# A change to a kernel

A Trainium2 kernel in Tile. Each change is traced through the code before it is run; then its result is given, and at the end why.

## The inputs

From the reference program:

~~~python
D_MODEL = 1024
BATCH = 1
SEQ = 512
DEPTH = 2
BLOCK_Q = 128
EPS = 1e-6
NEG_INF = -1e30
ROPE_THETA = 10000.0
MLA_HEADS = 8
MLA_Q_RANK = 256
MLA_KV_RANK = 128
MLA_NOPE = 64
MLA_ROPE = 32
MLA_QK = MLA_NOPE + MLA_ROPE
MLA_V = 64
SB_HEADS = 8
SB_DIM = 64
SB_WIDTH = SB_HEADS * SB_DIM
FOX_HEADS = 16
FOX_DIM = 64
FOX_WIDTH = FOX_HEADS * FOX_DIM
D_FF = ((8 * D_MODEL // 3 + 255) // 256) * 256
EVEN_IN = MLA_Q_RANK + MLA_KV_RANK + MLA_ROPE + 3 * SB_WIDTH
EVEN_OUT = MLA_HEADS * MLA_V + SB_WIDTH
ODD_IN = 3 * FOX_WIDTH + FOX_HEADS
ODD_OUT = FOX_WIDTH
DEPTH_2 = 1
N_MEM = 256
MLSTM_HEADS = 4
MLSTM_HEAD_DIM = D_MODEL // MLSTM_HEADS
MLSTM_DIM = MLSTM_HEADS * MLSTM_HEAD_DIM
MLSTM_CHUNK = 128
CONV_WIDTH = 4
SGU_GROUPS = 8
SGU_GROUP_DIM = D_MODEL // SGU_GROUPS
SGU_DIM = SGU_GROUPS * SGU_GROUP_DIM
SGU_CHUNK = 128
N_BRANCH = 2
IN_WIDTHS = (2 * MLSTM_DIM, MLSTM_DIM, MLSTM_DIM, MLSTM_HEADS, MLSTM_HEADS, SGU_DIM, SGU_DIM, N_BRANCH * D_MODEL)
def setup_inputs(seed=0):
    out = dict(first_inputs(seed))
    for name, value in second_inputs(seed + 1).items():
        if name != "x":
            out[name + "_2"] = value
    return out
def setup_inputs(seed=0):
    import zlib
    import numpy as np
    out = dict(_drawn_inputs(seed))
    spreads = {}
    factors = {'l0_mla_q_a_norm': 3.482,
     'l0_mla_q_norm': 2.677,
     'l0_mla_k_norm': 2.927,
     'norm_mix_g_2': 4.083,
     'b_gate_2': 8.0,
     'conv_b_2': 35.214,
     'mh_norm_g_2': 8.0,
     'sgu_norm_g_2': 5.923,
     'b_s_2': 5.2,
     'norm_x_g_2': 8.0,
     'norm_mem_g_2': 8.0,
     'norm_moe_g_2': 3.078,
     'b_rg_2': 29.988,
     'b_re_2': 19.912,
     'norm_f_g_2': 7.947}
    for name, (base, spread) in spreads.items():
        noise = np.random.default_rng([zlib.crc32(name.encode()), seed]).standard_normal(out[name].shape)
        drawn = base * np.exp(spread * noise) if base else spread * noise
        out[name] = __import__('jax').numpy.asarray(drawn.astype(out[name].dtype))
    for name, factor in factors.items():
        out[name] = (out[name] * factor).astype(out[name].dtype)
    return out
~~~

## The kernel

This version passes the check below. Parts that the changes do not touch are left out, as marked.

~~~python
from contextlib import ExitStack
import concourse.bass as bass
import concourse.tile as tile
from concourse import mybir
F32 = mybir.dt.float32
F32R = mybir.dt.float32r
BF = mybir.dt.bfloat16
I32 = mybir.dt.int32
U32 = mybir.dt.uint32
AF = mybir.ActivationFunctionType
ALU = mybir.AluOpType
AX = mybir.AxisListType
PSUM = bass.MemoryType.PSUM
D = 1024
# ... lines 15 to 22 left out
class K:
    def __init__(self, ctx, tc, a, o):
# ... lines 25 to 29 left out
        self.tmp = self.wstack.enter_context(tc.tile_pool(name="tmp", bufs=2))
        self.act = self.wstack.enter_context(tc.tile_pool(name="act", bufs=1))
        self.wp = self.wstack.enter_context(tc.tile_pool(name="wp", bufs=1))
        self.ps = e(tc.tile_pool(name="ps", bufs=4, space=PSUM))
# ... lines 34 to 39 left out
        self.ident = c.tile([128, 128], F32, name="ident")
# ... lines 41 to 50 left out
    def at(self):
        return self.pa.tile([128, 512], F32, name="at", tag="at")
    def mm(self):
        return self.ps.tile([128, 512], F32, name="mm", tag="mm")
# ... lines 55 to 88 left out
        mt(ps, ahi, bhi, start=start, stop=False)
        mt(ps, ahi, blo, start=False, stop=False)
        mt(ps, alo, bhi, start=False, stop=stop)
# ... lines 92 to 96 left out
        ps = [None] * nj
# ... lines 98 to 110 left out
    def ts_steps(self, src, nk, C, hT, evac, nt=4, first=False, last=False, whole=False, bank=None):
        ps = [None] * nt
# ... lines 113 to 121 left out
        for size in sizes:
            group = [kk for _ in range(size) for kk in next(pieces)]
            for t in range(nt):
                if group[0][0] == 0:
                    ps[t] = (bank or self.mm)()
                for k, hi, lo in group:
                    ah, al = hT(k)
                    sl = slice(t * 128, (t + 1) * 128)
# ... lines 130 to 135 left out
    def rstd(self, out, ss, n, act=False):
        nc = self.nc
        w = ss.shape[-1]
        P = ss.shape[0]
# ... lines 140 to 157 left out
    def bcast(self, src, n, name, pool=None, tag=None, eng=None, bufs=1):
        t = (pool or self.tmp).tile([128, n], F32, name=name, tag=tag or name, bufs=bufs)
        (eng or self.nc.gpsimd).dma_start(t[:], bass.AP(tensor=src.tensor, offset=src.offset, ap=[[0, 128], [1, n]]))
        return t
    def norm_tile(self, src, gb, n=D, act=True):
# ... lines 163 to 170 left out
    def split_out(self, ps, hi, lo):
        self.nc.scalar.copy(hi, ps)
        self.nc.vector.tensor_tensor(out=lo, in0=ps, in1=hi.bitcast(F32), op=ALU.subtract)
# ... lines 174 to 186 left out
    def norm_T(self, gb, act=True):
# ... lines 188 to 193 left out
    def ffn(self, g, wgu, wdn):
        nc = self.nc
        gb = self.bcast(g, D, "gb")
        with self.tc.tile_pool(name="ff", bufs=1) as fp:
# ... lines 198 to 209 left out
            for (b0, b1) in ((0, 6), (6, 11)):
                hs = []
                for b in range(b0, b1):
# ... lines 213 to 225 left out
                    if b == 0:
                        ps = [self.mm() for _ in range(4)]
                        for t in range(2):
                            sl = slice(t * 256, (t + 1) * 256)
# ... lines 230 to 244 left out
    def copy(self, i, out, src):
        if i % 2:
            self.nc.vector.tensor_copy(out, src)
        else:
            self.nc.scalar.copy(out, src)
# ... lines 250 to 377 left out
    def even_(self):
# ... lines 379 to 392 left out
        with ex(name="e_act", bufs=1) as ea:
# ... lines 394 to 399 left out
            with ex(name="e_pre", bufs=1) as ep:
# ... lines 401 to 430 left out
                for g in range(2):
# ... lines 432 to 445 left out
                    def ev_kv(t, ps):
# ... lines 447 to 458 left out
                        nc.gpsimd.tensor_tensor(out=x[:, :, 64:], in0=krr[:, t:t + 1, 64:].to_broadcast([128, 4, 32]), in1=ss[:, :, None].to_broadcast([128, 4, 32]), op=ALU.mult)
                        self.heads_T(x, 4, 96, mk[:, 4 * g:4 * g + 4], t)
                    ukv = self.ts_steps(a["w_ukv"][g], 1, 512, lambda k: (ckh[:, k], ckl[:, k]), ev_kv, bank=self.at)
                    if g == 0:
                        fill = self.ws_steps(a["w_sbq"], 8, 512, hT, ev_sq)
                    else:
                        fill = self.ts_steps(a["w_sbv"], 8, 512, hT, lambda t, ps: self.copy(t, sv[:, t, :], ps[:]))
# ... lines 466 to 469 left out
            with ex(name="e_at", bufs=1) as ep:
# ... lines 471 to 474 left out
                for pr in range(4):
# ... lines 476 to 482 left out
                    self.split_out(po[:], ohi[:, 4 + pr], olo[:, 4 + pr])
# ... lines 484 to 486 left out
    def odd(self):
        nc, a, tc = self.nc, self.a, self.tc
        self.table("natural_log_exp_and_others")
        hT = self.norm_T(self.bcast(a["l1_attn_norm"], D, "gb"))
        with tc.tile_pool(name="o_act", bufs=1) as oa:
            v = oa.tile([128, 4, D], F32, name="fv")
# ... lines 493 to 501 left out
            for b in range(2):
# ... lines 503 to 506 left out
                tm.append(t)
            def vproj(b, **kw):
                return self.ts_steps(a["w_fv"][b], 8, 512, hT, lambda t, ps: self.copy(t, v[:, t, b * 512:(b + 1) * 512], ps[:]), **kw)
            for _ in vproj(0, first=True):
                pass
            with tc.tile_pool(name="o_f", bufs=1) as of:
# ... lines 513 to 518 left out
                def ev_f(j, ps):
# ... lines 520 to 526 left out
                    for t in range(4):
                        nc.tensor.transpose(pt[:, t * 16:(t + 1) * 16], z[:, t * 128:(t + 1) * 128], self.ident[:16, :16])
# ... lines 529 to 536 left out
            with tc.tile_pool(name="o_at", bufs=1) as ep:
                qk = {}
                def proj(b):
                    for n in "qk":
                        qk[n, b] = ep.tile([128, 4, 512], F32, name="f" + n, tag="f" + n, bufs=2)
                    def ev(t, ps):
# ... lines 543 to 548 left out
                        nc.vector.tensor_tensor(out=x[:, :, :64], in0=p3, in1=ss[:, :, None].to_broadcast([128, 8, 64]), op=ALU.mult)
                        hs = slice(b * 4, b * 4 + 4)
                        nc.gpsimd.tensor_copy(x[:, 0:4, 64:65], dec[:, t, hs][:, :, None])
                        nc.gpsimd.tensor_copy(x[:, 4:8, 65:66], ndec[:, t, hs][:, :, None])
                        for i, (n, gg) in enumerate((("q", gq), ("k", gk))):
                            pt = self.tr()
                            for h in range(4):
                                nc.tensor.transpose(pt[:66, h * 128:(h + 1) * 128], x[:, 4 * i + h, :], self.ident[:])
# ... lines 557 to 573 left out
                for s in self.attn_steps(ep, [pair(p) for p in range(8)]):
                    next(fill, None)
                    if s % 4 == 3:
                        next(fill, None)
            self.out_proj(a["l1_w_o"], [oh1[:, k] for k in range(4)] + [oh2[:, k] for k in range(4)], [ol1[:, k] for k in range(4)] + [ol2[:, k] for k in range(4)])
    def mixer(self):
# ... lines 580 to 584 left out
        hT = self.norm_T(self.bcast(a["m_norm_mix"], D, "gb"))
        with tc.tile_pool(name="m_act", bufs=1) as ma:
            qT = ma.tile([128, 4, 8, 128], F32, name="qT")
            kT = ma.tile([128, 4, 8, 128], F32, name="kT", tag="kT")
            v = ma.tile([128, 4, 4, 257], F32, name="va", tag="va")
            vb = ma.tile([128, 4, D], F32, name="vb")
            C = ma.tile([128, 4, 2, 257], F32, name="C", tag="C")
            cols = ma.tile([128, 4, 16], F32, name="cols")
            dcol = ma.tile([128, 16], F32, name="dcol")
            cw = ma.tile([128, 16, 4], F32, name="cw")
            cb = ma.tile([128, 16], F32, name="cb")
            nsel = ma.tile([4, 4, 128], F32, name="nsel")
            G = ma.tile([4, 512], F32, name="G")
            mask_t = ma.tile([128, 128], BF, name="mask_t")
# ... lines 599 to 604 left out
            for blk in range(2):
                self.ts(a["m_w_v"][blk], 8, 512, hT, lambda t, ps: self.copy(t, v[:, t, 2 * blk:2 * blk + 2, :256], ps[:].rearrange("p (h d) -> p h d", d=256)), first=blk == 0)
            with tc.tile_pool(name="m_if", bufs=1) as mi:
# ... lines 608 to 619 left out
                sel = mi.tile([4, 4], F32, name="sel")
                ones = mi.tile([4, 128], F32, name="ones4")
# ... lines 622 to 626 left out
                g.memset(ones[:], 1.0)
                nc.vector.tensor_copy(sel[:], self.ident[:4, :4])
                nc.vector.tensor_scalar(nsel[:], sel[:, :, None].to_broadcast([4, 4, 128]), -1.0, None, op0=ALU.mult)
                def ev_if(j, ps):
# ... lines 631 to 639 left out
                    for c in range(4):
                        sl = slice(c * 128, (c + 1) * 128)
                        e = slice(c * 128 + 127, c * 128 + 128)
                        nc.vector.tensor_tensor_scan(G[:, sl], zero[:, sl], R[0:4, sl], m[:, c:c + 1], op0=ALU.add, op1=ALU.max)
                        tt(out=m[:, c + 1:c + 2], in0=b[:, e], in1=G[:, e], op=ALU.add)
                    for c in range(4):
                        sl = slice(c * 128, (c + 1) * 128)
                        e = slice(c * 128 + 127, c * 128 + 128)
                        nG = mi.tile([4, 1], F32, name="nG", tag="nG", bufs=2)
                        nc.vector.tensor_scalar(nG[:], G[:, e], -1.0, None, op0=ALU.mult)
                        nc.scalar.activation(R[32:36, sl], G[:, sl], AF.Exp, bias=m[:, c:c + 1], scale=-1.0)
                        nc.scalar.activation(R[96:100, sl], R[0:4, sl], AF.Exp, bias=nG[:])
# ... lines 652 to 655 left out
                    tt(out=dd[:], in0=dg[:, 0:1, :].to_broadcast([4, 4, 4]), in1=sel[:, :, None].to_broadcast([4, 4, 4]), op=ALU.mult)
                    pd = self.tr()
                    nc.tensor.matmul(pd[:, :16], ones[:], dd[:].rearrange("p h c -> p (h c)"), start=True, stop=True)
                    nc.vector.tensor_copy(dcol[:], pd[:, :16])
                    pt = self.tr()
                    for c in range(4):
                        nc.tensor.transpose(pt[:, c * 128:(c + 1) * 128], R[:, c * 128:(c + 1) * 128], self.ident[:])
                    nc.scalar.copy(cols[:].rearrange("p c (q h) -> p c q h", h=4), pt[:].rearrange("p (c q h) -> p c q h", q=4, h=32)[:, :, :, :4])
# ... lines 664 to 668 left out
            with mw as mp:
                def conv(dst, blk):
                    def ev(j, ps):
                        T = blk * 4 + j
                        f = T % 8
                        ac = mp.tile([128, 512], F32, name="ac", tag="ac", bufs=2)
                        nc.scalar.activation(ac[:], ps[:], AF.Identity, scale=cw[:, T, 3:4], bias=cb[:, T:T + 1])
                        for i in (1, 2, 3):
                            stt(ac[:, i:], ps[:, :512 - i], cw[:, T, 3 - i:4 - i], ac[:, i:], op0=ALU.mult, op1=ALU.add)
                        th = mp.tile([128, 512], F32, name="th", tag="th", bufs=2)
# ... lines 679 to 684 left out
                mhg = self.bcast(a["m_mh_norm"], D, "gb2", mp)
                nc.vector.tensor_scalar(mhg[:], mhg[:], 0.25, None, op0=ALU.mult)
                for c in range(4):
                    num = mp.tile([128, 4, 257], F32, name="num", tag="num", bufs=1)
                    ss = mp.tile([128, 4], F32, name="mss", tag="mss", bufs=2)
                    for h in range(4):
                        pe = self.at()
                        nc.tensor.matmul(pe[:, :128], nsel[:, h, :], G[:, c * 128:(c + 1) * 128], start=True, stop=False)
                        nc.tensor.matmul(pe[:, :128], self.identb[:], mask_t[:], start=False, stop=True)
                        E = mp.tile([128, 128], F32, name="E", tag="E", bufs=3)
                        nc.scalar.activation(E[:], pe[:, :128], AF.Exp, bias=cols[:, c, h:h + 1])
                        pS = self.at()
# ... lines 697 to 699 left out
                        pn = self.at()
                        nc.tensor.matmul(pn[:, :257], E[:], v[:, c, h, :], start=True, stop=True)
                        if c:
                            pq = self.at()
# ... lines 704 to 709 left out
                        if c < 3:
                            pk = self.tr()
                            for d in range(2):
                                nc.tensor.transpose(pk[:, d * 128:(d + 1) * 128], kT[:, c, 2 * h + d, :], self.ident[:])
                            kw = mp.tile([128, 256], F32, name="kw", tag="kw", bufs=2)
# ... lines 715 to 722 left out
                        sq = mp.tile([128, 256], F32, name="msq", tag="kw", bufs=2)
                        nc.scalar.activation(sq[:], num[:, h, :256], AF.Square, accum_out=ss[:, h:h + 1])
                    r = mp.tile([128, 4], F32, name="mr", tag="mr", bufs=2)
                    r2 = mp.tile([128, 4], F32, name="mr2", tag="mr2", bufs=2)
# ... lines 727 to 737 left out
                def gelu2(x, ps, th):
                    nc.scalar.copy(x, ps)
# ... lines 740 to 745 left out
                for blk in range(2):
                    def ev_sv(t, ps):
                        th = mp.tile([128, 512], F32, name="th", tag="th", bufs=2)
# ... lines 749 to 751 left out
                sgg = self.bcast(a["m_sgu_norm"], D, "gb")
                for t in range(4):
                    xs = vb[:, t, :]
                    sc = self.tmp.tile([128, D], F32, name="xn", tag="xn")
                    s1 = mp.tile([128, 1], F32, name="sgs", tag="sgs", bufs=2)
                    s2 = mp.tile([128, 1], F32, name="sgr", tag="sgr", bufs=2)
                    nc.scalar.activation(sc[:], xs, AF.Square, scale=0.5, accum_out=s1[:])
                    self.rstd(s2[:], s1[:], D)
                    nc.vector.tensor_scalar(s2[:], s2[:], 0.5, None, op0=ALU.mult)
                    stt(xs, xs, s2[:], sgg[:], op0=ALU.mult, op1=ALU.mult)
                wsT = mp.tile([128, 8, 128], F32, name="wsT", tag="num", bufs=1)
                bs = ma.tile([128, 8], F32, name="bsT")
# ... lines 764 to 766 left out
                mk = mp.tile([128, 128], F32, name="keep", tag="E", bufs=3)
                nc.vector.tensor_scalar(mk[:], self.jp[:], 0.0, None, op0=ALU.is_ge)
                g.tensor_tensor(out=wsT[:], in0=wsT[:], in1=mk[:, None, :].to_broadcast([128, 8, 128]), op=ALU.mult)
                for gr in range(8):
                    pm = self.at()
# ... lines 772 to 775 left out
                for blk in range(2):
                    def ev_u(t, ps):
                        th = mp.tile([128, 512], F32, name="th", tag="th", bufs=2)
                        x = mp.tile([128, 512], F32, name="ux", tag="ac", bufs=2)
# ... lines 780 to 783 left out
                def gate(w, dst, bias, after=None):
                    for blk in range(2):
                        if bias is not None:
                            gb = self.bcast(bias[blk * 512:(blk + 1) * 512], 512, *(("gb2", mp) if blk else ("gb",)))
                        def ev(t, ps):
                            th = mp.tile([128, 512], F32, name="th", tag="th", bufs=2)
                            if bias is None:
                                nc.scalar.activation(th[:], ps[:], AF.Tanh, scale=0.5)
                            else:
                                tt(out=th[:], in0=ps[:], in1=gb[:], op=ALU.add)
# ... lines 794 to 804 left out
                for blk, old in enumerate(("kT", "va")):
                    yT[blk] = ma.tile([128, 2, 4, 512], F32R, name=f"yT{blk}", tag=old)
# ... lines 807 to 811 left out
            self.cross_mem(ma.tile([128, 2, D], F32, name="mem", tag="C"))
            self.out_proj(a["m_w_out"], *[[yT[k // 4][:, i, k % 4] for k in range(8)] for i in range(2)])
    def cross_mem(self, mem):
# ... lines 815 to 821 left out
        gm = self.bcast(a["x_norm_mem"], D, "gb2", xm)
# ... lines 823 to 825 left out
    def cross(self, n1, n2, n3):
        nc, a, tc = self.nc, self.a, self.tc
        tt = nc.vector.tensor_tensor
        with tc.tile_pool(name="x_act", bufs=1) as xa:
            kT = xa.tile([128, 8, 256], F32, name="xkT")
            v = xa.tile([128, 2, D], F32, name="xv")
            qT = xa.tile([128, 8, 512], F32, name="xqT")
            mT = self.mT
            for b in range(2):
                self.ws(a["x_w_k"][b], 8, 512, mT, lambda j, ps: self.copy(j, kT[:, 4 * b + j, :], ps[:, :256]), N=256)
            for b in range(2):
                self.ts(a["x_w_v"][b], 8, 512, mT, lambda t, ps: self.copy(t, v[:, t, b * 512:(b + 1) * 512], ps[:]), nt=2)
            self.xstack.close()
            self.pieces, self.rings, self.next_piece = [], [], 0
# ... lines 840 to 842 left out
            self.ring(n1, "ring1", side="right")
            self.mark("x.q")
            hT = self.norm_T(self.bcast(a["x_norm_x"], D, "gb"))
            for b in range(2):
                self.ws(a["x_w_q"][b], 8, 512, hT, lambda j, ps: self.copy(j, qT[:, 4 * b + j, :], ps[:]))
            ohi, olo = self.new_T()
            self.mark("x.attn")
            def logits(s):
                h, i = s // 4, s % 4
                ps = self.at()
# ... lines 853 to 857 left out
                p = xa.tile([128, 256], F32, name="xp", tag="xp", bufs=5)
# ... lines 859 to 863 left out
            def values(s, p):
# ... lines 865 to 868 left out
                for m in range(2):
                    nc.tensor.transpose(pt[:, m * 128:(m + 1) * 128], p[:, m * 128:(m + 1) * 128], self.ident[:])
                pT = xa.tile([128, 256], F32, name="xpT", tag="xp", bufs=5)
                self.copy(i, pT[:], pt[:, :256])
# ... lines 873 to 875 left out
                if i == 3:
                    for d in range(2):
                        self.split_out(po[h][d][:], ohi[:, 2 * h + d], olo[:, 2 * h + d])
            po = {}
            p = [logits(0)]
            for s in range(16):
                if s < 15:
                    p.append(logits(s + 1))
                values(s, p[s])
        self.ring(n2, "ring2", side="right")
        self.out_proj(a["x_w_o"], [ohi[:, k] for k in range(8)], [olo[:, k] for k in range(8)])
    def piece(self):
# ... lines 888 to 892 left out
        for n, pool in self.rings:
# ... lines 894 to 896 left out
        t = pool.tile([128, 2, D], F32, name="ring", tag="ring", bufs=n)
# ... lines 898 to 900 left out
        self.pieces.append(t)
    def expert_regs(self, j):
        sl = lambda b: self.regs[0:1, b:b + 16][:, bass.ds(j, 1)]
        sp = [mybir.EngineType.SP]
        return (self.nc.values_load(sl(1), engines=sp, min_val=0, max_val=15),
                self.nc.values_load(sl(17), engines=sp, min_val=0, max_val=1))
# ... lines 907 to 913 left out
                s = self.a["e_w2"][bass.ds(reg[0], 1), 2 * (r - 4) + f, :, :, bass.ds(reg[1], 1), :].rearrange("a p f b c -> p (a f b) c")
                self.nc.sync.dma_start(t4[:, 2 * f:2 * f + 2], s)
    def ring(self, n, name, **kw):
        self.rings.append((n, self.ctx.enter_context(self.tc.tile_pool(name=name, bufs=1, **kw))))
        for i in range(n):
            self.piece()
    def moe(self, out):
        nc, a, tc = self.nc, self.a, self.tc
        g = nc.gpsimd
        tt = nc.vector.tensor_tensor
        stt = nc.vector.scalar_tensor_tensor
        ts = nc.vector.tensor_scalar
        red = nc.vector.tensor_reduce
        e = self.ctx.enter_context
        T, E = 64, 32
        ma = e(tc.tile_pool(name="moe_a", bufs=1, side="right"))
        code = ma.tile([128, 4, E], F32, name="code")
        gate = ma.tile([128, 4, E // 2, 3], F32, name="gate")
        ohb = ma.tile([128, 16, E + 1], BF, name="ohb")
        regs = ma.tile([128, 49], I32, name="regs")
        self.regs = regs
        tot = ma.tile([128, E], F32, name="tot")
        cap = ma.tile([128, E], F32, name="cap")
        second = ma.tile([128, E // 2], F32, name="second")
        gc = ma.tile([128, 8], F32, name="gc")
        io = ma.tile([128, 128], F32, name="io")
# ... lines 940 to 945 stand in the diff
        def gather(sel, early=False):
            xe = []
            def rows(ps, k0, ts_, flat=False):
                for k in range(2):
                    ks = slice((k0 + k) * 128, (k0 + k + 1) * 128)
                    for t in ts_:
                        for i in range(2):
                            pe.matmul(ps[:, k * 256:(k + 1) * 256], hs[t][i][:, ks], sel(t), start=t + i == 0 and not (flat and k), stop=t + i == 4, skip_group_check=flat)
            first = []
            if early:
                for k0 in (0, 2):
                    first.append(self.at())
                    rows(first[-1], k0, (0, 1), True)
                yield xe
            for k0 in range(0, 8, 2):
                if first:
                    ps = first.pop(0)
                    rows(ps, k0, (2, 3), True)
                else:
                    ps = self.at()
                    rows(ps, k0, range(4))
                xe.append(xp.tile([128, 2, 256], F32, name="xe", tag="xe", bufs=4))
                for k in range(2):
                    o, col = ps[:, k * 256:(k + 1) * 256], gc[:, k0 + k:k0 + k + 1]
                    if k0 % 4:
                        ts(xe[-1][:, k, :], o, col, None, op0=ALU.mult)
                    else:
                        nc.scalar.mul(xe[-1][:, k, :], o, col)
                yield xe
        with tc.tile_pool(name="moe_r", bufs=1, side="right") as mr:
            def T_(shape, name, dt=F32):
                return mr.tile(shape, dt, name=name)
            bias = self.bcast(a["e_b"], 36, "e_bias", mr)
# ... lines 979 to 988 left out
            tt(out=wr[:], in0=wr[:], in1=gc[:, :, None].to_broadcast([128, 8, 36]), op=ALU.mult)
            self.tmp = mr
            sel = ma.tile([128, 4, 2, 128], F32R, name="sel", tag="sel", bufs=1)
            for t in range(4):
# ... lines 993 to 995 left out
                for k0 in (0, 4):
                    pt = self.tr()
                    for k in range(4):
                        nc.tensor.transpose(pt[:, k * 128:(k + 1) * 128], xt[:, (k0 + k) * 128:(k0 + k + 1) * 128], self.ident[:])
                    self.copy(k0 // 4 if t < 2 else 0, hT[:, k0:k0 + 4, :], pt[:].rearrange("p (k c) -> p k c", c=128))
                nc.scalar.activation(sel[:].rearrange("p t a s -> p (t a s)"), xt, AF.Square, accum_out=ss[:])
                self.rstd(rs[:, t:t + 1], ss[:], D, True)
                ps = self.at()
# ... lines 1004 to 1007 left out
            hx = e(tc.tile_pool(name="moe_h", bufs=1, reuse_waits="tile"))
            xp = e(tc.tile_pool(name="moe_x", bufs=1, reuse_waits="tile"))
            hs = [[hx.tile([128, D], F32R, name=f"h{n}{t}") for n in "hl"] for t in range(4)]
            for t in range(4):
                xt, (hh, hl) = self.x[:, t, :], hs[t]
                nc.scalar.copy(hh[:], xt)
                g.tensor_tensor(out=hl[:], in0=xt, in1=hh[:].bitcast(F32), op=ALU.subtract)
            self.ring(self.n3, "ring3")
            def bc(t, n):
                return t[:, :, None].to_broadcast([128, t.shape[1], n])
            def first_max(v, n, r, m, q, j):
# ... lines 1019 to 1022 left out
                tt(out=q[:, r], in0=desc[:, None, :n].to_broadcast([128, r.stop - r.start, n]), in1=bc(j[:, r], n), op=ALU.is_equal)
# ... lines 1024 to 1027 left out
            def choose(r):
                first_max(L[:, r, 0:4], 4, r, gm, og, jx)
                ts(pen[:, r], og[:, r], 2e30, -1e30, op0=ALU.mult, op1=ALU.add)
                for t in range(r.start, r.stop):
                    tt(out=em[:, t].rearrange("p (g j) -> p g j", j=8), in0=L[:, t, 4:36].rearrange("p (g j) -> p g j", j=8), in1=pen[:, t, :, None].to_broadcast([128, 4, 8]), op=ALU.min)
# ... lines 1033 to 1037 left out
            with tc.high_priority(offset=200):
                steps = gather(lambda t: sel[:, t].rearrange("p a s -> p (a s)"), True)
                for r in (slice(0, 2), slice(2, 4)):
# ... lines 1041 to 1046 left out
                    for t in range(r.start, r.stop):
                        tt(out=sel[:, t].rearrange("p a (b s) -> p (a b) s", s=T), in0=code[:, t, :4][:, :, None].to_broadcast([128, 4, T]), in1=io[:, None, :T].to_broadcast([128, 4, T]), op=ALU.is_equal)
                    xe = next(steps)
# ... lines 1050 to 1069 left out
            pc = self.at()
# ... lines 1071 to 1074 left out
        mp = e(tc.tile_pool(name="moe_w", bufs=1, side="right", reuse_waits="tile"))
        self.mp, self.xp = mp, xp
        def hidden(pg, pu, gs, r):
            sg = mp.tile([128, 512], F32, name="sg", tag="sgm", bufs=1)
# ... lines 1079 to 1081 left out
        def turn(sg):
            pt = self.mm()
            for f in range(4):
                pe.transpose(pt[:, f * 128:(f + 1) * 128], sg[:, f * 128:(f + 1) * 128], self.ident[:])
            hT = mp.tile([128, 4, 128], F32, name="hT", tag="hT", bufs=1)
            nc.scalar.copy(hT[:].rearrange("p f s -> p (f s)"), pt[:])
            return hT
        def scatter(sel, cols, n):
            pt = self.tr()
            for t in range(4):
                pe.transpose(pt[:, t * 128:(t + 1) * 128], sel(t).bitcast(F32), self.ident[:])
            sT = mp.tile([128, 512], F32R, name="sT", tag="sT", bufs=2)
            nc.scalar.copy(sT[:], pt[:])
            pc = self.tr()
            for t in range(4):
                pe.matmul(pc[:, :n], sel(t).bitcast(F32), cols(t), start=t == 0, stop=t == 3)
            gs = mp.tile([128, 3], F32, name="gs", tag="gs", bufs=2)
            nc.vector.tensor_copy(gs[:, :n], pc[:, :n])
            return sT, gs
        def split_y(i, py):
            y = [mp.tile([128, 512], F32R, name=f"y{n}{i}", tag=f"y{n}" if i == 0 else t, bufs=1) for n, t in (("h", "hT"), ("l", "sgm"))]
            self.split_out(py[:], y[0][:], y[1][:])
            return slice(i * 512, (i + 1) * 512), y[0][:], y[1][:]
        def quarters(y):
            sl, yh, yl = y
            return [(slice(sl.start + c, sl.start + c + 256), yh[:, c:c + 256], yl[:, c:c + 256]) for c in (0, 256)]
        def combine(sT, ys):
            for sl, yh, yl in ys:
                for t in range(4):
                    ps = self.tr()
                    o = ps[:, :sl.stop - sl.start]
                    s_ = sT[:, t * 128:(t + 1) * 128]
                    pe.matmul(o, s_, yh, start=True, stop=False)
                    pe.matmul(o, s_, yl, start=False, stop=True)
                    xs = self.x[:, t, sl]
                    tt(out=xs, in0=xs, in1=o, op=ALU.add)
                    yield t, sl
        def block_rows(j):
            oh = mp.tile([128, E + 1], F32, name="oh_j", tag="oh_j", bufs=1)
            nc.vector.tensor_copy(oh[:, None, :], ohb[:, bass.ds(j, 1), :])
            pr_ = mp.tile([128, 4, E], F32, name="pr_j", tag="pr_j", bufs=1)
            cj = mp.tile([128, 4], F32, name="c_j", tag="c_j", bufs=1)
            gj = mp.tile([128, 4, 2], F32, name="g_j", tag="g_j", bufs=1)
            o3 = oh[:, None, :E].to_broadcast([128, 4, E])
# ... lines 1126 to 1132 left out
            sel = ma.tile([128, 4, 128], F32R, name="sel_j", tag="sel", bufs=1)
            tt(out=sel[:], in0=cj[:, :, None].to_broadcast([128, 4, 128]), in1=io[:, None, :].to_broadcast([128, 4, 128]), op=ALU.is_equal)
            xe = []
            for i in range(2):
                xs = mp.tile([128, 512], F32, name="xs_j", tag=("yh", "yl")[i], bufs=1)
                ps = self.at()
                sl = slice(i * 512, (i + 1) * 512)
                for t in range(4):
                    pe.matmul(ps[:], sel[:, t, :], hs[t][0][:, sl], start=t == 0, stop=False)
                    pe.matmul(ps[:], sel[:, t, :], hs[t][1][:, sl], start=False, stop=t == 3)
                self.copy(i, xs[:], ps[:])
                pt = self.tr()
                for k in range(4):
                    pe.transpose(pt[:, k * 128:(k + 1) * 128], xs[:, k * 128:(k + 1) * 128], self.ident[:])
                k4 = slice(4 * i, 4 * i + 4)
                xe.append(xp.tile([128, 4, 128], F32, name="xe_j", tag="xe", bufs=4))
                tt(out=xe[i][:], in0=pt[:].rearrange("p (k s) -> p k s", s=128), in1=gc[:, k4, None].to_broadcast([128, 4, 128]), op=ALU.mult)
            return (xe,) + scatter(lambda t: sel[:, t, :], lambda t: gj[:, t, :], 2)
        def block(rows, weights):
            xe, sT, gs = rows
            pg, pu = self.mm(), self.mm()
            for k in range(0, 8, 2):
                w = weights(k // 2)
                for kk in range(2):
                    for o, c in ((pg, 0), (pu, 512)):
                        pe.matmul(o[:], xe[k // 4][:, k % 4 + kk, :], w[:, kk, c:c + 512], start=k + kk == 0, stop=k + kk == 7)
            sg = hidden(pg, pu, gs[:, 0:1], gs[:, 1:2])
            hT = turn(sg)
            ys = []
            for i in range(2):
                py = self.mm()
                w = weights(4 + i)[:].rearrange("p a (b c) -> p (a b) c", c=512)
                for f in range(4):
                    pe.matmul(py[:], hT[:, f, :], w[:, f], start=f == 0, stop=f == 3)
                ys.append(split_y(i, py))
            return sT, ys
        def split():
            h = E // 2
            w = mp.tile([128, 4, E], F32, name="sp_w", tag="sgm", bufs=1)
            few = mp.tile([128, 2, h], F32, name="sp_q", tag="pr_j", bufs=1)
# ... lines 1173 to 1180 left out
            ts(few[:, 1], rowi[:].to_broadcast([128, h]), 32.0, 1 / 32, op0=ALU.is_lt, op1=ALU.mult)
            tt(out=second[:], in0=few[:, 0], in1=few[:, 1], op=ALU.mult)
            stt(second[:], rowi[:].to_broadcast([128, h]), 64.0, second[:], op0=ALU.is_ge, op1=ALU.add)
            tt(out=w[:], in0=code[:], in1=cap[:, None, :].to_broadcast([128, 4, E]), op=ALU.is_le)
# ... lines 1185 to 1187 left out
            stt(w2, s1, 1.0, few[:, 0:1].to_broadcast([128, 4, h]), op0=ALU.is_ge, op1=ALU.mult)
# ... lines 1189 to 1193 left out
        def further():
            q = xp.tile([128, 16, E], F32, name="ov_q", tag="xe", bufs=4)[:]
            tmp = mp.tile([128, 5, E], F32, name="ov", tag="pr_j", bufs=1)[:]
            nb, cum, one, ej, bj, cj = tmp[:, 0], tmp[:, 1], tmp[:, 2], tmp[:, 3, :16], tmp[:, 3, 16:], tmp[:, 4, :16]
# ... lines 1198 to 1203 left out
            j16 = io[:, :16, None].to_broadcast([128, 16, E])
            tt(out=q, in0=cum[:, None, :].to_broadcast([128, 16, E]), in1=j16, op=ALU.is_lt)
            red(out=ej, in_=q, op=ALU.add, axis=AX.X)
            ts(ej, ej, float(E - 1), 1.0, op0=ALU.min, op1=ALU.add)
            tt(out=ohb[:, :, :E], in0=io[:, None, :E].to_broadcast([128, 16, E]), in1=ej[:, :, None].to_broadcast([128, 16, E]), op=ALU.is_equal)
            tt(out=nb, in0=cum, in1=nb, op=ALU.subtract)
            tt(out=q, in0=ohb[:, :, :E], in1=nb[:, None, :].to_broadcast([128, 16, E]), op=ALU.mult)
            red(out=bj, in_=q, op=ALU.add, axis=AX.X)
            tt(out=q, in0=ohb[:, :, :E], in1=cap[:, None, :].to_broadcast([128, 16, E]), op=ALU.mult)
# ... lines 1213 to 1223 left out
        def quad(Q):
            sel = ma.tile([128, 4, 2, 128], F32R, name="sel", tag="sel", bufs=1)
            for t in range(4):
                for p in range(2):
                    c0 = 4 * Q + 2 * p
                    ts(sel[:, t, p], io[:], slot[:, t, c0:c0 + 1], None, op0=ALU.is_equal)
                    stt(sel[:, t, p], io[:], slot[:, t, c0 + 1:c0 + 2], sel[:, t, p].bitcast(F32), op0=ALU.is_equal, op1=ALU.add)
            return sel, gather(lambda t: sel[:, t].rearrange("p a s -> p (a s)"))
        def pair(P, sel):
            sT, gs = scatter(lambda t: sel[:, t, P % 2], lambda t: gate[:, t, P, :], 3)
            if P < 2:
                nc.vector.tensor_copy(gs[T:, 0:1], gs[T:, 1:2])
            else:
                ts(gs[:, 1:2], gs[:, 1:2], gs[:, 0:1], second[:, P:P + 1], op0=ALU.subtract, op1=ALU.mult)
                tt(out=gs[:, 0:1], in0=gs[:, 0:1], in1=gs[:, 1:2], op=ALU.add)
            return sT, gs
        def parts(P):
            if P < 2:
                return [(0, T, slice(0, 1)), (T, T, slice(1, 2))]
            x = nc.values_load(regs[0:1, 33 + P:34 + P], engines=[mybir.EngineType.PE], min_val=0, max_val=1)
            return [(0, 32, bass.ds(x, 1)), (32, 32, slice(0, 1)), (64, 64, slice(1, 2))]
        last = iter(())
        def over():
            ws = [self.place() for _ in range(2)]
            n_over = nc.values_load(regs[0:1, 0:1], min_val=0, max_val=15)
            with tc.For_i(0, n_over, 1) as j:
                reg = self.expert_regs(j)
                def dynamic(r):
                    self.load_one(ws[r % 2], reg, r)
                    return ws[r % 2]
                sT, ys = block(block_rows(j), dynamic)
                self.finish(combine(sT, ys[:1] + quarters(ys[1])), 0)
# ... lines 1256 to 1262 stand in the diff
            for k in range(8):
                next(last, None)
                w = take()
                for o, c in ((pg, 0), (pu, 512)):
                    for s0, n, h in runs:
                        pe.matmul(o[s0:s0 + n, :], xe[k // 2][:, k % 2, 128 * pr + s0:128 * pr + s0 + n], w[:, h, c:c + 512], start=k == 0, stop=k == 7)
# ... lines 1269 to 1274 stand in the diff
            sg = hidden(pg, pu, gs[:, 0:1], gs[:, 2:3])
            if P == 15:
                self.table("natural_log_exp_and_others")
            if pr and Q < 7:
                xe = next(steps)
            if not pr:
                cols = pair(P + 1, sel)
            hT = turn(sg)
            if pr and Q < 7:
                next(steps)
                cols = pair(P + 1, sel)
            if P == 0:
# ... lines 1287 to 1293 stand in the diff
                    py = self.mm()
                if P < 15:
                    w = take()[:].rearrange("p f (h c) -> p f h c", c=512)
                    for f in range(2):
# ... lines 1298 to 1318 stand in the diff
        self.mark("moe.over")
        over()
# ... lines 1321 to 1334 stand in the diff
            i += n in (4, 8)
            xs = self.x[:, t, sl]
            scr = self.xp.tile([128, 512], F32, name="fscr", tag="xe", bufs=4)
            nc.scalar.activation(scr[:, :sl.stop - sl.start], xs, AF.Square, accum_out=ss[:, i, t:t + 1])
            nc.gpsimd.tensor_tensor(out=self.o_rows[t][:, sl], in0=xs, in1=self.o_gb[:, sl], op=ALU.mult)
        if i == 2:
            rs = self.mp.tile([128, 4], F32, name="frs", tag="frs", bufs=1)
            nc.vector.tensor_tensor(out=rs[:], in0=ss[:, 0], in1=ss[:, 1], op=ALU.add)
            nc.vector.tensor_tensor(out=rs[:], in0=rs[:], in1=ss[:, 2], op=ALU.add)
            self.rstd(rs[:], rs[:], D, True)
            for t in range(4):
                o = self.o_rows[t]
                if t == 1:
                    nc.scalar.mul(o, o, rs[:, t:t + 1])
                else:
                    nc.vector.tensor_scalar(o, o, rs[:, t:t + 1], None, op0=ALU.mult)
                (nc.sync if t % 2 else nc.scalar).dma_start(self.o_out[t], o)
    def out_proj(self, w, hi, lo):
        self.mark("out_proj")
        for half in range(2):
            def ev(t, ps):
                xs = self.x[:, t, half * 512:(half + 1) * 512]
                self.nc.vector.tensor_tensor(out=xs, in0=xs, in1=ps[:], op=ALU.add)
            self.ts(w[half], 8, 512, lambda k: (hi[k], lo[k]), ev, last=half == 1)
TWO_PI = 6.283185307179586
# ... lines 1360 to 1365 left out
def pack(i):
    import numpy as np
    w = {}
    def blk(m, c):
        k, f = m.shape
        return np.ascontiguousarray(m.reshape(k // 128, 128, f // c, c).transpose(2, 1, 0, 3))
# ... lines 1372 to 1377 left out
    u = i["l0_mla_w_kv_up"].reshape(128, 2, 4, 2, 64).transpose(0, 1, 3, 2, 4).reshape(128, 1024)
    w["w_ukv"] = blk(u, 512)
    for l in ("l0", "l1"):
        g, u = i[l + "_w_gate"], i[l + "_w_up"]
        gu = np.stack([g.reshape(1024, 11, 256), u.reshape(1024, 11, 256)], 2).reshape(1024, 11 * 512)
        w[l + "_w_gu"] = blk(gu, 512)
        w[l + "_w_dn"] = blk(i[l + "_w_down"], 512)
        w[l + "_w_o"] = blk(i[l + "_w_o"], 512)
    win = i["w_in_2"][0]
    w["m_w_qk"] = blk(win[:, :2048], 512)
    w["m_w_v"] = blk(win[:, 2048:3072], 512)
    w["m_w_o"] = blk(win[:, 3072:4096], 512)
    z = np.zeros((1024, 28), np.float32)
    w["m_w_if"] = blk(np.concatenate([win[:, 4096:4100], z, win[:, 4100:4104], np.zeros((1024, 92), np.float32)], 1), 128)[0]
    w["m_w_u"] = blk(win[:, 4104:5128], 512)
    w["m_w_sv"] = blk(win[:, 5128:6152], 512)
    w["m_w_g"] = blk(win[:, 6152:], 512)
    w["m_w_out"] = blk(i["w_out_2"][0], 512)
    w["m_conv_w"] = np.ascontiguousarray(i["conv_w_2"][0].reshape(4, 16, 128).transpose(2, 1, 0))
    w["m_conv_b"] = np.ascontiguousarray(i["conv_b_2"][0].reshape(16, 128).T)
    w["m_w_sT"] = np.ascontiguousarray(i["w_s_2"][0].transpose(2, 0, 1))
    w["m_b_sT"] = np.ascontiguousarray(i["b_s_2"][0].T)
    w["m_b_if"] = np.ascontiguousarray(i["b_if_2"])
    w["m_b_gate"] = np.ascontiguousarray(i["b_gate_2"])
    w["m_norm_mix"] = np.ascontiguousarray(i["norm_mix_g_2"])
    w["m_mh_norm"] = np.ascontiguousarray(i["mh_norm_g_2"])
    w["m_sgu_norm"] = np.ascontiguousarray(i["sgu_norm_g_2"])
    w["x_w_q"] = blk(i["w_xq_2"][0], 512)
    w["x_w_k"] = blk(i["w_xkv_2"][0][:, :1024], 512)
    w["x_w_v"] = blk(i["w_xkv_2"][0][:, 1024:], 512)
    w["x_w_o"] = blk(i["w_xo_2"][0], 512)
    w["x_mem"] = np.ascontiguousarray(i["mem_2"])
# ... lines 1410 to 1416 stand in the diff
    w["e_w13"] = np.ascontiguousarray(w13.transpose(0, 2, 3, 1, 4))
    w2 = i["w2_2"][0].reshape(16, 2, 2, 2, 128, 2, 512)
    w["e_w2"] = np.ascontiguousarray(w2.transpose(0, 5, 2, 4, 3, 1, 6)).reshape(16, 4, 128, 2, 2, 512)
    w["e_w2_last"] = np.ascontiguousarray(i["w2_2"][0][30:].reshape(2, 4, 128, 4, 256).transpose(3, 2, 1, 0, 4))
    win = i["l1_w_in"]
    w["w_fqk"] = blk(np.stack([win[:, :1024].reshape(1024, 4, 256), win[:, 1024:2048].reshape(1024, 4, 256)], 2).reshape(1024, 2048), 512)
    w["w_fv"] = blk(win[:, 2048:3072], 512)
    w["w_f"] = blk(np.pad(win[:, 3072:], ((0, 0), (0, 112))), 128)[0]
    for n in ("l1_fox_f_bias", "l1_fox_q_norm", "l1_fox_k_norm", "x", "positions", "l0_attn_norm", "l0_mla_q_a_norm", "l0_mla_kv_a_norm", "l0_mla_q_norm", "l0_mla_k_norm", "l0_ffn_norm", "l1_attn_norm", "l1_ffn_norm"):
        w[n] = np.ascontiguousarray(i[n])
    return w
def build(ctx, tc, a, out):
    k = K(ctx, tc, a, out)
    nc = tc.nc
    x3 = a["x"][0].rearrange("(t p) d -> p t d", p=128)
    for t in range(4):
        nc.sync.dma_start(k.x[:, t, :], x3[:, t, :])
    k.even()
    k.ffn(a["l0_ffn_norm"], a["l0_w_gu"], a["l0_w_dn"])
    k.odd()
    k.ffn(a["l1_ffn_norm"], a["l1_w_gu"], a["l1_w_dn"])
    k.mixer()
    k.cross(7, 1, 8)
    k.moe(out)
def kernel(**inputs):
    import numpy as np
    import concourse.bacc as bacc
    from concourse.bass_utils import run_bass_kernel_spmd
    arrays = pack({n: np.asarray(v) for n, v in inputs.items()})
    nc = bacc.Bacc("TRN2", target_bir_lowering=False, num_devices=1)
    a = {n: nc.dram_tensor(n, v.shape, mybir.dt.from_np(v.dtype), kind="ExternalInput").ap() for n, v in arrays.items()}
    out = nc.dram_tensor("out", (1, S, D), F32, kind="ExternalOutput").ap()
# ... lines 1449 to 1452 left out
~~~

## The check

Each version is built for the chip and then run in the instruction-level simulator with its race detector on. The run must end, and the outputs must be finite and agree with the reference within bounds. A version can fail by a data race, a semaphore race, a deadlock, NaN or inf, wrong values, a read of memory that it has not written, or a refusal by the build. The simulator fills memory that was never written with NaN and refuses most reads of bytes that still belong to an earlier tile. Tile gives a tile its slot at its first write; tiles of one tag take their slots in the order in which the code first writes them, while other ready work may be reordered; a deadlock over slots is found when the kernel is built. The race detector takes semaphore waits and drains, with what follows from them, as order. Queue order serves between TensorE's matmuls and transposes, except in the row-tile case below; on another engine it does not order a compute instruction's write after an earlier compute instruction's read, whatever the distance. It also counts as data races, when nothing orders them, two engines on one PSUM bank and 32-partition quadrant, reads included; two matmuls from different row tiles of one tiling mode into one bank and quadrant; and two Pool instructions in which different Q7 cores both read or both write the same 16 partitions, the cores being counted from each operand's start partition. A wait on an engine's compute instruction covers its earlier compute instructions. Most reads of SBUF or PSUM bytes last written under another tensor's name are refused, padding included.

## Change 1, to the kernel above

~~~diff
--- before.py
+++ after.py
@@ -940,6 +940,10 @@
         rowi = ma.tile([128, 1], F32, name="rowi")
         g.iota(rowi[:], pattern=[[0, 1]], base=0, channel_multiplier=1, allow_small_or_imprecise_dtypes=True)
         slot = ma.tile([128, 4, E], F32, name="slot")
+        ones = ma.tile([128, 128], F32, name="ones")
+        g.memset(ones[:], 1.0)
+        fc = ma.tile([128, 8], F32, name="f_gain_c")
+        nc.gpsimd.dma_start(fc[:], a["norm_f_c"])
         g.iota(io[:], pattern=[[1, 128]], base=1, channel_multiplier=0, allow_small_or_imprecise_dtypes=True)
         nc.gpsimd.dma_start(gc[:], a["e_norm_c"])
         pe = Pinned(nc.tensor, tc)
@@ -1256,7 +1260,8 @@
         for P in range(16):
             Q, pr = P // 2, P % 2
             if P == 15:
-                self.final(out)
+                norm = self.final(out, pe, fc, ones)
+                next(norm)
             self.mark(f"moe{Q}.{pr}")
             runs = parts(P)
             pg, pu = self.mm(), self.mm()
@@ -1269,6 +1274,8 @@
                 self.piece()
                 if not pr and k in (0, 2, 4):
                     next(steps, None)
+                if P == 15 and k in (1, 2):
+                    next(norm)
                 if P == 0 and k == 6:
                     cols = pair(0, sel)
             sT, gs = cols
@@ -1287,7 +1294,7 @@
                 split()
             if not pr and Q < 7:
                 sel, steps = quad(Q + 1)
-            ys = []
+            ys, done = [], []
             for q in range(4):
                 i, c = q // 2, slice(q % 2 * 256, q % 2 * 256 + 256)
                 if q % 2 == 0:
@@ -1298,21 +1305,22 @@
                         for s0, n, h in runs:
                             pe.matmul(py[s0:s0 + n, :], hT[:, q % 2 * 2 + f, s0:s0 + n], w[:, f, h], start=f + q % 2 == 0, stop=f + q % 2 == 2)
                     self.piece()
+                    if q % 2:
+                        ys.append(split_y(i, py))
                 else:
                     w = take()[:].rearrange("p a (b h c) -> p (a b) h c", h=2, c=256)
                     for f in range(4):
                         for s0, n, h in runs:
                             pe.matmul(py[s0:s0 + n, c], hT[:, f, s0:s0 + n], w[:, f, h], start=f == 0, stop=f == 3)
-                if P == 15 and q > 1:
-                    if q == 2:
-                        y = [xp.tile([128, 512], F32R, name=f"y{n}x", tag="xe", bufs=4) for n in "hl"]
-                    yc = slice(i * 512 + c.start, i * 512 + c.stop), y[0][:, c], y[1][:, c]
-                    self.split_out(py[:, c], yc[1], yc[2])
-                    self.finish(combine(sT, [yc]), q - 1)
-                elif q % 2:
-                    ys.append(split_y(i, py))
-                    if P == 15:
-                        self.finish(combine(sT, ys), 0)
+                    if q == 1:
+                        done.append(split_y(0, py))
+                    elif q > 1:
+                        y = [xp.tile([128, 256], F32R, name=f"y{n}x", tag="xe", bufs=4)[:] for n in "hl"]
+                        self.split_out(py[:, c], *y)
+                        done.append((slice(i * 512 + c.start, i * 512 + c.stop), *y))
+                        self.finish(combine(sT, [done[q - 2]]), q - 2)
+            if P == 15:
+                self.finish(combine(sT, [done[2]]), 2)
             last = combine(sT, ys) if P < 15 else iter(())
             if P == 1:
                 further()
@@ -1321,14 +1329,22 @@
     def place(self):
         n, pool = self.rings[0]
         return pool.tile([128, 2, D], F32, name="ring", tag="ring", bufs=n)
-    def final(self, out):
+    def final(self, out, pe, gain, ones):
         nc, mp = self.nc, self.mp
+        self.o_ss = mp.tile([128, 3, 4], F32, name="fss")
+        self.tmp = mp
+        self.o_out = out[0].rearrange("(t p) d -> t p d", p=128)
         rows = [self.place(), self.place()]
         self.o_rows = [rows[t // 2][:, t % 2] for t in range(4)]
-        self.o_out = out[0].rearrange("(t p) d -> t p d", p=128)
-        self.o_gb = self.bcast(self.a["norm_f"], D, "ring", self.rings[0][1], "ring", bufs=self.rings[0][0])
-        self.o_ss = mp.tile([128, 3, 4], F32, name="fss")
-        self.tmp = mp
+        gb = self.place()
+        self.o_gb, diag = gb[:, 0], gb[:, 1]
+        nc.vector.tensor_tensor(out=diag.rearrange("p (k c) -> p k c", c=128), in0=self.ident[:, None, :].to_broadcast([128, 8, 128]), in1=gain[:, :, None].to_broadcast([128, 8, 128]), op=ALU.mult)
+        yield
+        for i in range(2):
+            ps, sl = self.at(), slice(i * 512, (i + 1) * 512)
+            pe.matmul(ps[:], ones[:], diag[:, sl], start=True, stop=True)
+            self.copy(i, self.o_gb[:, sl], ps[:])
+            yield
     def finish(self, steps, i):
         nc, ss = self.nc, self.o_ss
         for n, (t, sl) in enumerate(steps):
@@ -1410,7 +1426,7 @@
     w["x_norm_x"] = np.ascontiguousarray(i["norm_x_g_2"])
     w["x_norm_mem"] = np.ascontiguousarray(i["norm_mem_g_2"])
     w["e_norm_c"] = np.ascontiguousarray(i["norm_moe_g_2"].reshape(8, 128).T)
-    w["norm_f"] = np.ascontiguousarray(i["norm_f_g_2"])
+    w["norm_f_c"] = np.ascontiguousarray(i["norm_f_g_2"].reshape(8, 128).T)
     w["e_b"] = np.concatenate([i["b_rg_2"][0], i["b_re_2"][0]])
     w["e_w_r"] = blk(np.concatenate([i["w_rg_2"][0], i["w_re_2"][0]], 1), 36)[0]
     w13 = np.stack([i["w1_2"][0], i["w3_2"][0]], 2).reshape(16, 2, 8, 128, 1024)
~~~

### Trace

1. Inventory of the diff.
   - Setup adds `ones` [128,128] F32 and `fc` [128,8] F32 in `moe_a`, with a Pool memset and a Pool-queue DMA from `norm_f_c`.
   - At P=15, `final` becomes a generator taking `pe, fc, ones`. `next` runs on it before the loop and at k = 1, 2.
   - The down-projection tail gains a `done` list. `split_y` for P<15 moves inside its branch. The y tiles for q = 2, 3 become [128,256] under tag `xe`, and each `finish` comes one quarter later.
   - `final` builds the norm gain in a ring tile `gb` (halves `o_gb` and `diag`), with two matmuls through `self.at()`, instead of a broadcast DMA.
   - `pack` replaces `norm_f` by `norm_f_c`.

2. Are the new inputs written before use? `g.memset(ones[:], 1.0)` covers all 128 columns. `dma_start(fc[:], a["norm_f_c"])` moves [128,8] into [128,8], since `reshape(8,128).T` has that shape. The printed readers of `norm_f` are gone with the bcast. Both tiles sit in `ma`, entered on `self.ctx`, so they live to the end. A left-out line of `moe` that rebinds `ones` or `fc` cannot be checked; no printed line does.

3. Generator count. The first `next(norm)` sets `o_ss`, `tmp`, `o_out`, the rows and `diag`, then reaches the first `yield`. The call at k=1 runs i=0 and yields; the one at k=2 runs i=1 and yields. Three calls meet three yields, so there is no StopIteration. The first `finish` is in the q loop, after all three.

4. Values. `diag[p, 128k+c]` = ident[p,c] · fc[p,k]. The matmul gives the sum over p of 1 · diag, which is fc[c,k]. With fc[c,k] = norm_f[128k+c], every partition of `o_gb` gets norm_f in column order. Each output sums one nonzero product with 127 zeros. Both operands are F32, and the output of 512 F32 fills exactly one 2 KiB bank. The copies then cover columns 0..511 (ACT) and 512..1023 (DVE), so all 1024 are written.

5. Operand legality. The diag product is [128,8,128] on VectorE: in0 broadcasts ident over k, in1 broadcasts fc over c, both inputs in SBUF from partition 0. Starting in the same quadrant, they are outside the two-quadrant hang case the Trainium skill gives in "VectorE: DVE Perf Modes". No Pool instruction touches PSUM; `finish` reads only SBUF `o_gb`.

6. Which ring slot does `gb` get, and can it block? The rings have 7+1+8 = 16 slots and each P takes 12 pieces. At P=15, 180 are taken and 192 exist in all. With 16 prefetched, all pieces are issued (180+16 > 192). The mapping of pieces to rings is in left-out lines. If by index mod 16, pieces 180..191 hold slots 4..15 and ring 1 has slots 0..3, last read in P=14. `gb`, two rows and later `ws` all draw on ring 1. The old code also took three tiles here, with the gain first written in `final` and the rows in `finish`. The order of first writes is thus gain, rows, `ws`, as before. The DVE write of `diag` waits on earlier P=14 matmuls that do not depend on it.

7. PSUM for the gain: `self.at()` at k=1, 2, while groups `pg` and `pu` are open. Live tiles have separate banks, so `start=True` in the `at` bank clears bits only there, per "PSUM — Partial Sum Buffer". For odd P the k loop advances no gather step, and the last gathers ended with earlier evacuations. ACT frees the first at bank and DVE the second; neither copy depends on a later PE instruction.

8. Tail, q by q at P=15. q=0: four matmuls into py[:, 0:256]. q=1: into py[:, 256:512], then `done[0] = split_y(0, py)` with columns 0..511. q=2: a new py, y tiles A, B; `done[1]` has columns 512..767; `finish(done[0], 0)`. q=3: tiles C, D; `done[2]` has 768..1023; `finish(done[1], 1)`. After the loop: `finish(done[2], 2)`. Each combine yields four steps, so `n in (4, 8)` never fires and i stays 0, 1, 2. The norm and the stores run only at i=2, after all squares. The `ss` columns are each written once, with old and new column ranges equal.

9. Does the P<15 path survive? `if q % 2: ys.append(split_y(i, py))` sits after both f loops of q=1 and q=3, so `ys` has two entries and `last = combine(sT, ys)` is as before.

10. Deadlock on tag `xe` with four slots? The four `xe` tiles of P=15 die with the k loop. A, B take two. The four `fscr` of the first finish have no reader and cycle through the other two. C, D then take those two. Now A, B, C, D fill all four, while the next `fscr` needs one. A and B are last read by the matmuls at t=3 of combine(done[1]), but the first `fscr` is at t=0. Does the t=3 matmul need that `fscr`? Its `tr` bank is freed by `tt(out=xs, in0=xs, in1=o)` on DVE for an earlier t. That tt needs only its own matmul and x. The Square on ACT waits for A's or B's release; neither PE nor those DVE adds wait for that Square. The cycle does not close: PE runs t=0..3, A and B free, then `fscr` proceeds.

11. Last finish: C, D live, two slots free of A, B, so `fscr` cycles again. The first-write order A, B, fscr×4, C, D, fscr×4, fscr×4 is compatible with the dependencies. C is written by an ACT copy that waits for q=3's matmuls, which depend on no later `fscr`.

12. py bank at q=2/q=3: ACT and DVE read columns 0..255 while PE wants 256..511. Tile serializes same-bank accesses of different engines within a tensor. The `start` at q=3 clears bits of a finished group only, leaving its data.

13. Dtypes: the y tiles are F32R with `[:]`, so `hi.bitcast(F32)` gets an access pattern as before. `combine` uses `o = ps[:, :256]`, matching 256-wide yh, yl. The 1 KiB tiles fit the 2 KiB `xe` slot.

14. Space. Growth is 512 + 32 = 544 bytes per partition. Printed terms at the `moe_w` peak:
   - rings 131072, x 16384, hs 32768, xp 8192: 188416;
   - `moe_a` before the change about 8008;
   - `moe_w` about 13200;
   - ident 512.

   With 544 this makes about 210680 against about 212,800, some 2100 left. The remaining constants, `desc` and unseen `moe_w` tiles are in left-out lines, as is most of `moe_r`. The total cannot be completed; this stays open as a build risk.

15. Weighing. The riskiest new access is the four simultaneous y tiles against `fscr` in tag `xe`; it closes because `combine` frees its `tr` banks by the DVE add alone. The gain arithmetic, generator count and column bookkeeping hold. No fault is found on printed lines; the residual doubt is SBUF space and a hidden rebinding. The forecast is a pass.

Verdict before the run: it passes the check (chance of passing: 80 in 100).

### Result

The version passed the check.

## Why change 1 passed

A near version deadlocked:

~~~text
DeadlockException: Deadlock detected!
Tile f_row_19033 (needed by I-19034, InstDMACopy from kernel.py::1290) is waiting for a slot of tag 'hh0' of pool 'moe_h' (bufs=1); all of that tag's slots are held by hh0_15581.
If the tiles on a line above must be live at the same time, raise bufs= for their tag or give some of them another tag.
  line 1458, in kernel: with tile.TileContext(nc) as tc, ExitStack() as ctx:
~~~

From that version to this one (the hunks that bear on the fault; 3 others are left out):

~~~diff
--- before.py
+++ after.py
@@ -941,6 +941,8 @@
         g.iota(rowi[:], pattern=[[0, 1]], base=0, channel_multiplier=1, allow_small_or_imprecise_dtypes=True)
         slot = ma.tile([128, 4, E], F32, name="slot")
-        ones = ma.tile([1, 128], F32, name="ones")
+        ones = ma.tile([128, 128], F32, name="ones")
         g.memset(ones[:], 1.0)
+        fc = ma.tile([128, 8], F32, name="f_gain_c")
+        nc.gpsimd.dma_start(fc[:], a["norm_f_c"])
         g.iota(io[:], pattern=[[1, 128]], base=1, channel_multiplier=0, allow_small_or_imprecise_dtypes=True)
         nc.gpsimd.dma_start(gc[:], a["e_norm_c"])
@@ -1259,5 +1261,6 @@
             Q, pr = P // 2, P % 2
             if P == 15:
-                self.final(out)
+                norm = self.final(out, pe, fc, ones)
+                next(norm)
             self.mark(f"moe{Q}.{pr}")
             runs = parts(P)
@@ -1272,4 +1275,6 @@
                 if not pr and k in (0, 2, 4):
                     next(steps, None)
+                if P == 15 and k in (1, 2):
+                    next(norm)
                 if P == 0 and k == 6:
                     cols = pair(0, sel)
@@ -1286,17 +1291,9 @@
                 next(steps)
                 cols = pair(P + 1, sel)
-            if P == 14:
-                row = hx.tile([1, D], F32, name="f_row", tag="hh0")
-                nc.gpsimd.dma_start(row[:], a["norm_f"].rearrange("(o d) -> o d", o=1))
-                self.o_gb = ma.tile([128, D], F32, name="f_gain", tag="sel", bufs=1)
-                for i in range(2):
-                    ps = self.at()
-                    pe.matmul(ps[:], ones[:], row[:, i * 512:(i + 1) * 512], start=True, stop=True)
-                    self.copy(i, self.o_gb[:, i * 512:(i + 1) * 512], ps[:])
             if P == 0:
                 split()
             if not pr and Q < 7:
                 sel, steps = quad(Q + 1)
-            ys = []
+            ys, done = [], []
             for q in range(4):
                 i, c = q // 2, slice(q % 2 * 256, q % 2 * 256 + 256)
@@ -1332,11 +1330,20 @@
         n, pool = self.rings[0]
         return pool.tile([128, 2, D], F32, name="ring", tag="ring", bufs=n)
-    def final(self, out):
+    def final(self, out, pe, gain, ones):
         nc, mp = self.nc, self.mp
+        self.o_ss = mp.tile([128, 3, 4], F32, name="fss")
+        self.tmp = mp
+        self.o_out = out[0].rearrange("(t p) d -> t p d", p=128)
         rows = [self.place(), self.place()]
         self.o_rows = [rows[t // 2][:, t % 2] for t in range(4)]
-        self.o_out = out[0].rearrange("(t p) d -> t p d", p=128)
-        self.o_ss = mp.tile([128, 3, 4], F32, name="fss")
-        self.tmp = mp
+        gb = self.place()
+        self.o_gb, diag = gb[:, 0], gb[:, 1]
+        nc.vector.tensor_tensor(out=diag.rearrange("p (k c) -> p k c", c=128), in0=self.ident[:, None, :].to_broadcast([128, 8, 128]), in1=gain[:, :, None].to_broadcast([128, 8, 128]), op=ALU.mult)
+        yield
+        for i in range(2):
+            ps, sl = self.at(), slice(i * 512, (i + 1) * 512)
+            pe.matmul(ps[:], ones[:], diag[:, sl], start=True, stop=True)
+            self.copy(i, self.o_gb[:, sl], ps[:])
+            yield
     def finish(self, steps, i):
         nc, ss = self.nc, self.o_ss
~~~

The likeliest place to break was where the final gain lives. The near version put its source row in `hx.tile([1, D], F32, name="f_row", tag="hh0")`. The message says that `f_row_19033` waits for the single `hh0` slot, held by `hh0_15581`, which is `hs[0][0]`. That tile is not finished at P=14: `over()` comes later, and `block_rows` reads `hs[t][0][:, sl]`. The message does not print the closing leg. Likely it is this: `sel_j` shares one `sel` slot with the earlier `f_gain`, `f_gain` needs `f_row`, and the last `hh0` reads need `sel_j`.

The passing version deletes the `f_row` block. `fc` has its own `ma` storage, and `gb = self.place()` holds both gain and diagonal in ring1. `k.cross(7, 1, 8)` gives that ring 7 slots. Two rows, `gb` and the two tiles of `over()` make 5, and the P=15 weights that share the tag are consumed without needing the finished rows. `hh0` and `sel` keep their old tenants. The rule, from the checker's statement and the message, is that a tag with one slot cannot take a new tile before the last read of its holder.

On a chip. No chip run of this version is shown, and a pass in the simulator leaves that open.

The trace in hindsight. The forecast was right. Step 6 comes nearest to deciding it, by asking whether the gain's slot can block, but it never names the live `hh0` tile.

Step 6 is false in "ring 1 has slots 0..3": `cross(7, 1, 8)` gives 7, so under its assumed mod-16 mapping slots 4 to 6 still hold P=15 weights. That mapping is in left-out lines.

Step 8 is false in "four matmuls": `parts(15)` returns three runs, so four `f` give 12. It is also false in "columns are each written once": `over()` can write them again, since its `combine` yields 12 steps and moves `i` from 0 to 2.

The pass settles the space doubt of step 14 and the rebinding doubt of step 2.

To carry over. When a late tile is given the tag of an earlier one with a single slot, look for readers of the holder in everything written afterwards, including an overflow loop such as `over()`, and for a second shared tag that makes those readers wait on the new tile.
